# Delta block: where the modulation (ada) tile matmuls sit in the PE stream, with the PSUM tensor they share with the delta-rule products

A Trainium2 kernel in raw Bass, reviewed for correctness before it was run.

## The reference

~~~python
import math
import jax, jax.numpy as jnp
from jax import lax
import numpy as np
D_MODEL = 1024
BATCH = 1
SEQ = 256
DEPTH = 2
DEC_BATCH = 8
DEC_SEQ = 4
PAST_LEN = 2048
PAGE_SIZE = 128
MIX = D_MODEL
HEAD_DIM = 64
A_W = MIX // 4
B_W = (3 * MIX) // 8
C_W = MIX - A_W - B_W
A_DK = HEAD_DIM
A_DV = HEAD_DIM
A_HEADS = A_W // A_DV
B_BD = HEAD_DIM
B_BLOCKS = B_W // B_BD
C_DK = HEAD_DIM
C_DV = HEAD_DIM
C_HEADS = C_W // C_DV
LRU_C = 8.0
CONV_W = 4
CHUNK = 64
DN_CONV_CH = 2 * C_HEADS * C_DK + C_W
IN_SPLITS = (A_HEADS * A_DK, A_HEADS * A_DK, A_W, A_W, B_W, B_W,
             C_HEADS * C_DK, C_HEADS * C_DK, C_W, C_W, C_HEADS, C_HEADS)
N_IN = sum(IN_SPLITS)
PEER_HEADS = 8
PEER_DQ = 128
PEER_NKEYS = 128
PEER_TOPK = 16
PEER_N = PEER_NKEYS * PEER_NKEYS
PEER_BLOCK = 256
EPS = 1e-6
kernel_name = 'hymba_hgrn2_rglru_gdn_peer_step'
def rmsnorm(x, g):
    xf = x.astype(jnp.float32)
    y = xf * lax.rsqrt(jnp.mean(xf * xf, axis=-1, keepdims=True) + EPS)
    return (y * g.astype(jnp.float32)).astype(x.dtype)
def gated_head_norm(o, z, g):
    of = o.astype(jnp.float32)
    y = of * lax.rsqrt(jnp.mean(of * of, axis=-1, keepdims=True) + EPS)
    return y * g.astype(jnp.float32) * jax.nn.silu(z.astype(jnp.float32))
def l2norm(x):
    return x * lax.rsqrt(jnp.sum(x * x, axis=-1, keepdims=True) + EPS)
def causal_conv(x, buf, w, b=None):
    xp = jnp.concatenate([buf.astype(x.dtype), x], axis=1)
    L = x.shape[1]
    y = xp[:, 0:L] * w[0]
    for k in range(1, CONV_W):
        y = y + xp[:, k:k + L] * w[k]
    if b is not None:
        y = y + b
    return y, xp[:, -(CONV_W - 1):]
def chunk_len(L):
    return CHUNK if L % CHUNK == 0 else L
def to_chunks(x, C):
    B, L = x.shape[:2]
    x = x.reshape((B, L // C, C) + x.shape[2:])
    if x.ndim == 5:
        return jnp.transpose(x, (1, 0, 3, 2, 4))
    return jnp.transpose(x, (1, 0, 3, 2))
def from_chunks(o):
    nc, B, H, C, d = o.shape
    return jnp.transpose(o, (1, 0, 3, 2, 4)).reshape(B, nc * C, H, d)
def hgrn2_chunked(q, k, v, log_f, S0):
    C = chunk_len(q.shape[1])
    mask = jnp.tril(jnp.ones((C, C), bool))[:, :, None]
    def step(S, inp):
        qc, kc, vc, lf = inp
        G = jnp.cumsum(lf, axis=2)
        Gl = G[:, :, -1]
        o_inter = jnp.einsum('bhik,bhkv->bhiv', qc * jnp.exp(G), S)
        diff = G[:, :, :, None, :] - G[:, :, None, :, :]
        decay = jnp.exp(jnp.where(mask, diff, -jnp.inf))
        A = jnp.einsum('bhik,bhjk,bhijk->bhij', qc, kc, decay)
        o = o_inter + jnp.einsum('bhij,bhjv->bhiv', A, vc)
        S = S * jnp.exp(Gl)[..., None] + jnp.einsum('bhjk,bhjv->bhkv', kc * jnp.exp(Gl[:, :, None, :] - G), vc)
        return S, o
    S, o = lax.scan(step, S0, (to_chunks(q, C), to_chunks(k, C), to_chunks(v, C), to_chunks(log_f, C)))
    return from_chunks(o), S
def delta_chunked(q, k, v, beta, g, S0):
    C = chunk_len(q.shape[1])
    strict = jnp.tril(jnp.ones((C, C), bool), -1)
    incl = jnp.tril(jnp.ones((C, C), bool))
    eye = jnp.eye(C, dtype=jnp.float32)
    def step(S, inp):
        qc, kc, vc, bc, gc = inp
        G = jnp.cumsum(gc, axis=-1)
        eG = jnp.exp(G)
        diff = G[..., :, None] - G[..., None, :]
        dec_s = jnp.exp(jnp.where(strict, diff, -jnp.inf))
        dec_i = jnp.exp(jnp.where(incl, diff, -jnp.inf))
        M = eye + bc[..., :, None] * jnp.einsum('bhik,bhjk->bhij', kc, kc) * dec_s
        rhs = bc[..., None] * (vc - eG[..., None] * jnp.einsum('bhik,bhkv->bhiv', kc, S))
        E = lax.linalg.triangular_solve(M, rhs, left_side=True, lower=True)
        qk = jnp.einsum('bhik,bhjk->bhij', qc, kc) * dec_i
        o = eG[..., None] * jnp.einsum('bhik,bhkv->bhiv', qc, S) + jnp.einsum('bhij,bhjv->bhiv', qk, E)
        Gl = G[..., -1]
        S = jnp.exp(Gl)[..., None, None] * S + jnp.einsum('bhjk,bhjv->bhkv', kc * jnp.exp(Gl[..., None] - G)[..., None], E)
        return S, o
    S, o = lax.scan(step, S0, (to_chunks(q, C), to_chunks(k, C), to_chunks(v, C), to_chunks(beta, C), to_chunks(g, C)))
    return from_chunks(o), S
def rglru_scan(a, b, h0):
    b = b.at[:, 0].add(a[:, 0] * h0)
    def comb(l, r):
        return (l[0] * r[0], r[0] * l[1] + r[1])
    _, h = lax.associative_scan(comb, (a, b), axis=1)
    return h, h[:, -1]
def split_cols(z):
    offs = [int(o) for o in np.cumsum(IN_SPLITS)[:-1]]
    return jnp.split(z, offs, axis=-1)
def mixer(h, st, lb, p):
    f32 = jnp.float32
    Bsz, L, _ = h.shape
    dt = h.dtype
    z = h @ p['w_in']
    aq, af, ai, ag, bx, by, cq, ck, cv, cz, cb, ca = split_cols(z)
    f = lb + (1.0 - lb) * jax.nn.sigmoid(af.astype(f32))
    qa = (jax.nn.silu(aq.astype(f32)) * A_DK ** -0.5).reshape(Bsz, L, A_HEADS, A_DK)
    ka = (1.0 - f).reshape(Bsz, L, A_HEADS, A_DK)
    lfa = jnp.log(f).reshape(Bsz, L, A_HEADS, A_DK)
    va = ai.astype(f32).reshape(Bsz, L, A_HEADS, A_DV)
    oa, S_a = hgrn2_chunked(qa, ka, va, lfa, st[0].astype(f32))
    oa = gated_head_norm(oa, ag.reshape(Bsz, L, A_HEADS, A_DV), p['a_norm_g']).reshape(Bsz, L, A_W).astype(dt)
    xc, buf_b = causal_conv(bx, st[2], p['lru_conv_w'], p['lru_conv_b'])
    xcf = xc.astype(f32)
    xblk = xcf.reshape(Bsz, L, B_BLOCKS, B_BD)
    r = jax.nn.sigmoid(jnp.einsum('blnd,nde->blne', xblk, p['lru_wa'].astype(f32)).reshape(Bsz, L, B_W) + p['lru_ba'])
    ig = jax.nn.sigmoid(jnp.einsum('blnd,nde->blne', xblk, p['lru_wx'].astype(f32)).reshape(Bsz, L, B_W) + p['lru_bx'])
    log_a = -LRU_C * r * jax.nn.softplus(-p['lru_L'].astype(f32))
    a = jnp.exp(log_a)
    bt = jnp.sqrt(-jnp.expm1(2.0 * log_a)) * ig * xcf
    hs, hT = rglru_scan(a, bt, st[1].astype(f32))
    ob = (hs * jax.nn.gelu(by.astype(f32))).astype(dt)
    qkv, buf_c = causal_conv(jnp.concatenate([cq, ck, cv], axis=-1), st[4], p['dn_conv_w'])
    qkv = jax.nn.silu(qkv.astype(f32))
    qc, kc, vc = jnp.split(qkv, [C_HEADS * C_DK, 2 * C_HEADS * C_DK], axis=-1)
    qc = l2norm(qc.reshape(Bsz, L, C_HEADS, C_DK)) * C_DK ** -0.5
    kc = l2norm(kc.reshape(Bsz, L, C_HEADS, C_DK))
    vc = vc.reshape(Bsz, L, C_HEADS, C_DV)
    beta = jax.nn.sigmoid(cb.astype(f32))
    gdec = -jnp.exp(p['dn_A_log'].astype(f32)) * jax.nn.softplus(ca.astype(f32) + p['dn_dt_bias'])
    oc, S_c = delta_chunked(qc, kc, vc, beta, gdec, st[3].astype(f32))
    oc = gated_head_norm(oc, cz.reshape(Bsz, L, C_HEADS, C_DV), p['dn_norm_g']).reshape(Bsz, L, C_W).astype(dt)
    out = jnp.concatenate([oa, ob, oc], axis=-1) @ p['w_out']
    new_st = (S_a.astype(st[0].dtype), hT.astype(st[1].dtype), buf_b.astype(st[2].dtype),
              S_c.astype(st[3].dtype), buf_c.astype(st[4].dtype))
    return out, new_st
def peer(h, wq, k1, k2, u, v):
    Bsz, L, D = h.shape
    T = Bsz * L
    nblk = -(-T // PEER_BLOCK)
    hb = jnp.pad(h.reshape(T, D), ((0, nblk * PEER_BLOCK - T), (0, 0))).reshape(nblk, PEER_BLOCK, D)
    half = PEER_DQ // 2
    def blk(xb):
        q = (xb @ wq).reshape(-1, PEER_HEADS, 2, half)
        s1 = jnp.einsum('thd,nd->thn', q[:, :, 0], k1)
        s2 = jnp.einsum('thd,nd->thn', q[:, :, 1], k2)
        v1, i1 = lax.top_k(s1, PEER_TOPK)
        v2, i2 = lax.top_k(s2, PEER_TOPK)
        cand = (v1[..., :, None] + v2[..., None, :]).reshape(-1, PEER_HEADS, PEER_TOPK * PEER_TOPK)
        cidx = (i1[..., :, None] * PEER_NKEYS + i2[..., None, :]).reshape(-1, PEER_HEADS, PEER_TOPK * PEER_TOPK)
        sc, pos = lax.top_k(cand, PEER_TOPK)
        idx = jnp.take_along_axis(cidx, pos, axis=-1)
        gw = jax.nn.softmax(sc.astype(jnp.float32), axis=-1)
        act = jax.nn.gelu(jnp.einsum('thkd,td->thk', jnp.take(u, idx, axis=0), xb).astype(jnp.float32))
        return jnp.einsum('thk,thkd->td', (gw * act).astype(xb.dtype), jnp.take(v, idx, axis=0))
    y = lax.map(blk, hb).reshape(-1, D)[:T]
    return y.reshape(Bsz, L, D)
def trunk(x, c, states, stk, lb_all, final_norm_g):
    new = [[] for _ in range(5)]
    for l in range(DEPTH):
        p = {name: arr[l] for name, arr in stk.items()}
        mod = jax.nn.silu(c) @ p['w_ada'] + p['b_ada']
        sh1, sc1, gt1, sh2, sc2, gt2 = jnp.split(mod, 6, axis=-1)
        h = rmsnorm(x, p['norm1_g']) * (1.0 + sc1[:, None]) + sh1[:, None]
        mo, st = mixer(h, tuple(s[l] for s in states), lb_all[l], p)
        x = x + gt1[:, None] * mo
        h = rmsnorm(x, p['norm2_g']) * (1.0 + sc2[:, None]) + sh2[:, None]
        x = x + gt2[:, None] * peer(h, p['peer_wq'], p['peer_k1'], p['peer_k2'], p['peer_u'], p['peer_v'])
        for j in range(5):
            new[j].append(st[j])
    y = rmsnorm(x, final_norm_g)
    return y, [jnp.stack(n) for n in new]
def setup_inputs(seed: int = 0) -> dict:
    key = jax.random.key(seed)
    ks = iter(jax.random.split(key, 48))
    f32 = jnp.float32
    def nrm(shape, s):
        return jax.random.normal(next(ks), shape, f32) * s
    a0 = jax.random.uniform(next(ks), (DEPTH, B_W), f32, 0.9, 0.999)
    sa = a0 ** (1.0 / LRU_C)
    dtv = jnp.exp(jax.random.uniform(next(ks), (DEPTH, C_HEADS), f32, math.log(1e-3), math.log(0.1)))
    return {
        'x_prompt': nrm((BATCH, SEQ, D_MODEL), 1.0),
        'x_sample': nrm((DEC_BATCH, DEC_SEQ, D_MODEL), 1.0),
        'state_hgrn': nrm((DEPTH, DEC_BATCH, A_HEADS, A_DK, A_DV), 0.5),
        'state_lru_h': nrm((DEPTH, DEC_BATCH, B_W), 0.5),
        'state_lru_conv': nrm((DEPTH, DEC_BATCH, CONV_W - 1, B_W), 1.0),
        'state_dn': nrm((DEPTH, DEC_BATCH, C_HEADS, C_DK, C_DV), 0.3),
        'state_dn_conv': nrm((DEPTH, DEC_BATCH, CONV_W - 1, DN_CONV_CH), 1.0),
        'c_prompt': nrm((BATCH, D_MODEL), 1.0),
        'c_sample': nrm((DEC_BATCH, D_MODEL), 1.0),
        'w_ada': nrm((DEPTH, D_MODEL, 6 * D_MODEL), 0.5 * D_MODEL ** -0.5),
        'b_ada': nrm((DEPTH, 6 * D_MODEL), 0.01),
        'norm1_g': 1.0 + nrm((DEPTH, D_MODEL), 0.01),
        'norm2_g': 1.0 + nrm((DEPTH, D_MODEL), 0.01),
        'w_in': nrm((DEPTH, D_MODEL, N_IN), D_MODEL ** -0.5),
        'lb_param': nrm((DEPTH, A_HEADS * A_DK), 0.1),
        'a_norm_g': 1.0 + nrm((DEPTH, A_DV), 0.01),
        'lru_conv_w': nrm((DEPTH, CONV_W, B_W), CONV_W ** -0.5),
        'lru_conv_b': nrm((DEPTH, B_W), 0.01),
        'lru_wa': nrm((DEPTH, B_BLOCKS, B_BD, B_BD), B_BD ** -0.5),
        'lru_ba': nrm((DEPTH, B_W), 0.01),
        'lru_wx': nrm((DEPTH, B_BLOCKS, B_BD, B_BD), B_BD ** -0.5),
        'lru_bx': nrm((DEPTH, B_W), 0.01),
        'lru_L': jnp.log(sa) - jnp.log1p(-sa),
        'dn_conv_w': nrm((DEPTH, CONV_W, DN_CONV_CH), CONV_W ** -0.5),
        'dn_A_log': jnp.log(jax.random.uniform(next(ks), (DEPTH, C_HEADS), f32, 1.0, 16.0)),
        'dn_dt_bias': dtv + jnp.log(-jnp.expm1(-dtv)),
        'dn_norm_g': 1.0 + nrm((DEPTH, C_DV), 0.01),
        'w_out': nrm((DEPTH, MIX, D_MODEL), MIX ** -0.5),
        'peer_wq': nrm((DEPTH, D_MODEL, PEER_HEADS * PEER_DQ), D_MODEL ** -0.5),
        'peer_k1': nrm((DEPTH, PEER_NKEYS, PEER_DQ // 2), (PEER_DQ // 2) ** -0.5),
        'peer_k2': nrm((DEPTH, PEER_NKEYS, PEER_DQ // 2), (PEER_DQ // 2) ** -0.5),
        'peer_u': nrm((DEPTH, PEER_N, D_MODEL), D_MODEL ** -0.5),
        'peer_v': nrm((DEPTH, PEER_N, D_MODEL), PEER_HEADS ** -0.5),
        'final_norm_g': 1.0 + nrm((D_MODEL,), 0.01),
    }
def reference(x_prompt, x_sample, state_hgrn, state_lru_h, state_lru_conv, state_dn, state_dn_conv,
              c_prompt, c_sample, w_ada, b_ada, norm1_g, norm2_g, w_in, lb_param, a_norm_g,
              lru_conv_w, lru_conv_b, lru_wa, lru_ba, lru_wx, lru_bx, lru_L,
              dn_conv_w, dn_A_log, dn_dt_bias, dn_norm_g, w_out,
              peer_wq, peer_k1, peer_k2, peer_u, peer_v, final_norm_g):
    stk = dict(w_ada=w_ada, b_ada=b_ada, norm1_g=norm1_g, norm2_g=norm2_g, w_in=w_in,
               a_norm_g=a_norm_g, lru_conv_w=lru_conv_w, lru_conv_b=lru_conv_b,
               lru_wa=lru_wa, lru_ba=lru_ba, lru_wx=lru_wx, lru_bx=lru_bx, lru_L=lru_L,
               dn_conv_w=dn_conv_w, dn_A_log=dn_A_log, dn_dt_bias=dn_dt_bias, dn_norm_g=dn_norm_g,
               w_out=w_out, peer_wq=peer_wq, peer_k1=peer_k1, peer_k2=peer_k2,
               peer_u=peer_u, peer_v=peer_v)
    lbs = jax.nn.softmax(lb_param.astype(jnp.float32), axis=0)
    lb_all = jnp.cumsum(lbs, axis=0) - lbs[0]
    sample_states = (state_hgrn, state_lru_h, state_lru_conv, state_dn, state_dn_conv)
    prompt_states = tuple(jnp.zeros((DEPTH, BATCH) + s.shape[2:], s.dtype) for s in sample_states)
    y_prompt, pst = trunk(x_prompt, c_prompt, prompt_states, stk, lb_all, final_norm_g)
    y_sample, sst = trunk(x_sample, c_sample, sample_states, stk, lb_all, final_norm_g)
    p_hgrn, p_lru_h, p_lru_conv, p_dn, p_dn_conv = pst
    s_hgrn, s_lru_h, s_lru_conv, s_dn, s_dn_conv = sst
    return (y_prompt, y_sample, p_hgrn, p_lru_h, p_lru_conv, p_dn, p_dn_conv,
            s_hgrn, s_lru_h, s_lru_conv, s_dn, s_dn_conv)
_drawn_inputs = setup_inputs
def setup_inputs(seed=0):
    import zlib
    import numpy as np
    out = dict(_drawn_inputs(seed))
    spreads = {}
    factors = {'norm1_g': 3.355,
     'norm2_g': 34.157,
     'a_norm_g': 43.443,
     'lru_ba': 40.606,
     'lru_bx': 31.147,
     'dn_norm_g': 36.712,
     'final_norm_g': 31.381,
     'lru_conv_b': 5.018}
    for name, (base, spread) in spreads.items():
        noise = np.random.default_rng([zlib.crc32(name.encode()), seed]).standard_normal(out[name].shape)
        drawn = base * np.exp(spread * noise) if base else spread * noise
        out[name] = __import__('jax').numpy.asarray(drawn.astype(out[name].dtype))
    for name, factor in factors.items():
        out[name] = (out[name] * factor).astype(out[name].dtype)
    return out
~~~

## The kernel before

This version failed with a data race:

~~~text
PsumBankConflict: PSUM bank conflict (core 0): DVE READ(ps_4) and the earlier PE WRITE(ps_4) both use PSUM bank 7, partitions 0-31, and nothing orders them: the earlier instruction is PE instruction #1311 and engine DVE is only synchronized with PE instructions through #1299. Two engines may not access one 2048-byte PSUM bank within the same 32-partition quadrant at the same time, reads included and whether or not their bytes overlap (here partitions 0-127 on PE and 0-127 on DVE): the bank is one single-ported RAM per partition and the hardware does not arbitrate. On trn2 the NEFF runs to completion and NRT reports TRAINIUM_NC_ERROR_TYPE_PSUM_COLLISION (NRT_EXEC_COMPLETED_WITH_ERR, code 1004), a colliding read can return corrupted data and a colliding Activation or DVE write is mostly dropped; measured for every pairing of a PE write, an Activation read or write and a DVE read or write in one block, clean across quadrants and across banks. Order the two with a semaphore wait, or put them on different banks. (neuron-cc's scheduler fences such pairs, in a pass concourse does not run; Tile serializes the accesses to each PSUM bank.)
Prior Instruction I-3009 :  PE Matmult out=[dt.float32@ps_4_set+905:[[1024, 128], [1, 9]]] in=[dt.float32@cond_set+27:[[72, 128], [1, 9]], dt.float32@ring_set+384:[[3072, 128], [1, 128]]] start_tensor_calc=False stop_tensor_calc=False tile_size=(128, 128) tile_position=(0, 0) 
[cut]
~~~

Parts that the change does not touch are left out, as marked.

~~~python
from contextlib import ExitStack, contextmanager
import concourse.bass as bass
from concourse import mybir
F32 = mybir.dt.float32
BF16 = mybir.dt.bfloat16
F32R = mybir.dt.float32r
U32 = mybir.dt.uint32
ALU = mybir.AluOpType
ACT = mybir.ActivationFunctionType
AX = mybir.AxisListType.X
ds = bass.ds
P = 128
D = 1024
KD = D // P
DEPTH = 2
NP = 256
NB, NS = 8, 4
NT = NP + NB * NS
EPS = 1e-6
HD = 64
CONV = 4
A_PAIRS, B_TILES, C_PAIRS = 2, 3, 3
C_HEADS = 6
HEADS, NKEYS, TOPK = 8, 128, 16
RING = 3
PARTS = 3
IN_TILES = 26
MODS = 6 * KD
LOCAL_ADA = [[*range(3 * KD, 4 * KD)], [*range(4 * KD, 5 * KD)]]
HGRN_ADA = [*range(2 * KD, 3 * KD), *range(5 * KD, 6 * KD), 0, 1]
DELTA_ADA = [*range(2, 2 * KD)]
DELTA_TURNS = (5, 5, 4)
T_IN = 0
T_BETA = T_IN + IN_TILES
T_LOCAL0 = T_BETA + 1
T_GATE = T_LOCAL0 + KD
T_LOCAL1 = T_GATE + 1
T_HGRN = T_LOCAL1 + KD
T_DELTA = T_HGRN + len(HGRN_ADA)
T_OUT = T_DELTA + len(DELTA_ADA)
T_QUERY = T_OUT + KD
T_U = T_QUERY + KD
T_V = T_U + NKEYS
TILES = T_V + NKEYS
SILU_Z = [0, 1, 6, 7, 23, 24, 25]
PLAIN_Z = [4, 5, 8, 9, 10, 14, 15, 16, 17, 18, 19, 20, 21, 22]
SIGM_Z = [2, 3]
GELU_Z = [11, 12, 13]
Z_ORDER = SILU_Z + PLAIN_Z + SIGM_Z + GELU_Z
XP = CONV - 1 + NP
XS = CONV - 1 + NS
XW = XP + NB * XS
YW = XW - (CONV - 1)
SS = NS + 1
SW = NP + NB * SS
SMALL = {}
# ... lines 57 to 64 left out
SMALL_W = _at
MIXC = {}
# ... lines 67 to 72 left out
MIXC_W = _at
KEEP_W = 3 * P + 1 + 3 * KD
OUTS = {}
# ... lines 76 to 80 left out
OUTS_W = _at
STATE_W = (A_PAIRS + C_PAIRS) * (1 + NB) * HD
# ... lines 83 to 117 left out
def signals(nc, names):
    with ExitStack() as ctx:
        sems = {n: ctx.enter_context(nc.semaphore(n)) for n in names.split()}
# ... lines 121 to 124 left out
class Memory:
    def __init__(self, nc, ctx):
        def sb(name, shape, dtype=F32):
            return ctx.enter_context(nc.sbuf_tensor(name, shape, dtype))
# ... lines 129 to 146 left out
        self.loaded = [ctx.enter_context(nc.semaphore(f"tile_loaded{i}")) for i in range(RING)]
        self.done = [ctx.enter_context(nc.semaphore(f"tile_done{i}")) for i in range(RING)]
# ... lines 149 to 254 left out
def ada_tile(pe, m, t, out):
    m.wait_tile(pe, t)
    for k in range(KD):
        mm = pe.matmul(out, m.tile(t)[:, k, :], m.cond[:, k, :], start=(k == 0), stop=(k == KD - 1))
    return mm.then_inc(m.done[t % RING], 1)
def mod_cols(ps_mod, first, n):
    return ps_mod[:, 9 * first:9 * (first + n)]
def add_bias(link, m, first, end, psum, bias=None):
# ... lines 263 to 269 left out
def setup_block(nc, m, stream, x_in, c_in, keep_in):
    TURNS = 4
    names = "cond_loaded keep_loaded x_loaded cond_ready step mod_summed"
    with signals(nc, names) as s, signals(nc, " ".join(f"ada_loaded{g}" for g in range(TURNS))) as loaded, \
            nc.psum_tensor("ps_first", [P, 512], F32) as ps, nc.Block() as block:
# ... lines 275 to 277 left out
        def _(sp):
            sp.dma_start(m.cond[:, :, :], c_in).then_inc(s["cond_loaded"], 16)
            for g in range(TURNS):
                for i in range(share):
                    a = g * share + i
                    t = T_HGRN + HGRN_ADA.index(a) if a in HGRN_ADA else T_DELTA + DELTA_ADA.index(a)
                    sp.dma_start(tiles[:, a, :], stream[DEPTH - 1, t, :, :]).then_inc(loaded[f"ada_loaded{g}"], 16)
                if g == 0:
# ... lines 286 to 295 left out
        def _(pe):
            pe.wait_ge(s["cond_ready"], 1)
            for a in range(2 * KD):
                if a % share == 0:
                    pe.wait_ge(loaded[f"ada_loaded{a // share}"], 16 * share)
                for k in range(KD):
                    mm = pe.matmul(mod_cols(ps, a, 1), tiles[:, a, k * P:(k + 1) * P], m.cond[:, k, :],
                                   start=(k == 0), stop=(k == KD - 1))
            mm.then_inc(s["mod_summed"], 1)
        @block.vector
        def _(v):
            link = Chain(v, s["step"])
            v.wait_ge(s["keep_loaded"], 16)
            v.wait_ge(s["mod_summed"], 1)
            add_bias(link, m, 0, 2 * KD, mod_cols(ps, 0, 2 * KD), m.first_bias)
            norm_gain(link, m, 0, m.first_norm)
def project_block(nc, m, l, hr, stream, small_in, mixc_in, state_in):
    names = ("small_loaded mixc_loaded states_loaded squares_ready sums_ready root_ready "
             "h_ready step z_out pads_ready hi_ready lo_ready parts_used h_hi h_lo")
    with signals(nc, names) as s, nc.psum_tensor("ps_z", [P, 4, 512], F32) as ps_z, \
            nc.psum_tensor("ps_sum", [P, 512], F32) as ps_sum, nc.Block() as block:
# ... lines 317 to 381 left out
        def _(pe):
# ... lines 383 to 394 left out
            w = m.tile(T_BETA)
# ... lines 396 to 400 left out
def local_block(nc, m, l, stream, ps_mod):
    names = ("step act_step conv_b conv_c xb_ready gates_out soft_in soft_exp decay_ready a_ready root_in root_ready "
             "qkv_ready qk_squares qk_sums qk_root qk_inverse qk_spread resets_ready outs_ready")
    with signals(nc, names) as s, nc.psum_tensor("ps_q", [P, 7, 512], F32) as ps, nc.Block() as block:
# ... lines 405 to 429 left out
        def _(pe):
            for i, c in enumerate(LOCAL_ADA[0]):
                ada_tile(pe, m, T_LOCAL0 + i, mod_cols(ps_mod, c, 1))
            m.wait_tile(pe, T_GATE)
            pe.wait_ge(s["xb_ready"], 2)
# ... lines 435 to 440 left out
            def more(first, end):
                for i in range(first, end):
                    ada_tile(pe, m, T_LOCAL1 + i, mod_cols(ps_mod, LOCAL_ADA[1][i], 1))
            more(0, 5)
            pe.wait_ge(s["qk_squares"], 1)
# ... lines 446 to 558 left out
def hgrn_block(nc, m, l, stream, ps_mod):
    C = 8
    BLOCKS = NP // C
    TB = P // C
    TOK = ((0, P), (P, P), (NP, NB * NS))
    names = ("step pool_step lb_ready lb_out f_ready gates_ready qt_ready pairs_ready sums_ready kt_ready turned "
             "kt_out values_done vm_ready u_ready u_out scan_ready inter_ready products_ready")
    with signals(nc, names) as s, nc.psum_tensor("ps_sums", [P, 3, 512], F32) as ps_sums, \
            nc.psum_tensor("ps_outer", [P, 4, 512], F32) as ps_outer, nc.Block() as block:
# ... lines 568 to 605 left out
        def _(sp):
            load_many(sp, m, stream, l, T_HGRN + RING, T_DELTA + RING)
        @block.scalar
        def _(act):
# ... lines 610 to 654 left out
        def _(pe):
# ... lines 656 to 662 left out
            def more(first, end):
                for i in range(first, end):
                    ada_tile(pe, m, T_HGRN + i, mod_cols(ps_mod, HGRN_ADA[i], 1))
            more(0, 2)
            distance(0)
# ... lines 668 to 681 left out
                return pe.matmul(ps_sums[rows, pair, t:t + n], state[rows], qt[rows, pair, t:t + n], start=True, stop=True)
            def read_states(turn):
                pe.wait_ge(s["scan_ready"], turn + 1)
                for b in range(turn * TB // 2 + 1, min((turn + 1) * TB // 2 + 1, BLOCKS)):
                    for pair in range(A_PAIRS):
                        for r in range(2):
                            mm = inter(pair, r, C * b, C, after[:, pair, b - 1, :])
                return mm
            for turn in range(4):
                tt = turn // 2
                pe.wait_ge(s["vm_ready"], turn + 1)
                for pair in range(A_PAIRS):
                    n = 2 * turn + pair
                    if n >= 4:
                        pe.wait_ge(s["u_out"], n - 3)
                    for r in range(2):
                        rows = slice(r * HD, (r + 1) * HD)
                        mm = pe.matmul(ps_outer[rows, n % 4, :], ktt[:, tt, pair, rows],
                                       vm[:, turn % 2, 2 * pair + r, :, :], start=True, stop=True)
                    mm.then_inc(s["u_ready"], 1)
                if turn == 0:
                    pe.wait_ge(s["qt_ready"], 1)
                    pe.wait_ge(s["values_done"], 1)
                    for b in range(NB):
                        for pair in range(A_PAIRS):
                            for r in range(2):
                                inter(pair, r, NP + NS * b, NS, m.state0[:, pair, b, :])
                if turn >= 2:
                    read_states(turn - 2)
                    more(9 + 2 * turn, 11 + 2 * turn)
            more(17, len(HGRN_ADA))
            read_states(2)
            pe.wait_ge(s["vm_ready"], 5)
            pe.wait_ge(s["u_out"], 8)
            for pair in range(A_PAIRS):
                for r in range(2):
                    rows = slice(r * HD, (r + 1) * HD)
                    mm = pe.matmul(ps_outer[rows, pair, :], ktt[0:NB * NS, 2, pair, rows], vm[0:NB * NS, 0, 2 * pair + r, :, :],
                                   start=True, stop=True)
            mm.then_inc(s["u_ready"], 1)
            mm = read_states(3)
            mm.then_inc(s["inter_ready"], 1)
        @block.vector
        def _(ve):
            link = Chain(ve, s["step"])
            ve.tensor_tensor(lb, m.par("lb")[:, A_PAIRS:2 * A_PAIRS], m.par("lb")[:, 0:A_PAIRS], ALU.subtract).then_inc(
                s["lb_ready"], 1)
            ve.wait_ge(s["lb_out"], 1)
            link(ve.tensor_scalar(lb, lb, m.par("lb_on"), None, ALU.mult))
            link(ve.tensor_scalar(omlb, lb, -1.0, 1.0, ALU.mult, ALU.add))
            for pair in range(A_PAIRS):
                link(ve.tensor_scalar(gate[1][:, pair, :], m.zact[:, 2 + pair, :], omlb[:, pair:pair + 1],
                                      lb[:, pair:pair + 1], ALU.mult, ALU.add))
            link(ve.tensor_scalar(key[:, :, :], gate[1][:, :, :], -1.0, 1.0, ALU.mult, ALU.add))
            ve.sem_inc(s["f_ready"], 1)
            link(ve.tensor_scalar(q[:, :, :], m.zact[:, 0:2, :], HD ** -0.5, None, ALU.mult))
            def pairs(d):
                if d >= 2:
                    ve.wait_ge(s["pairs_ready"], d - 1)
                for sample in kinds(d):
                    n = length(sample)
                    dst = compact((pair_s if sample else pair_p)[:, d % 2, :], sample, d)
                    if d == 0:
                        link(ve.tensor_tensor(dst, blocks(q, sample, 0, n), blocks(key, sample, 0, n), ALU.mult))
                    else:
                        link(ve.tensor_tensor(dst, blocks(q, sample, d, n), blocks(gate[d], sample, d, n), ALU.mult))
                        link(ve.tensor_tensor(dst, dst, blocks(key, sample, 0, n - d), ALU.mult))
                ve.sem_inc(s["products_ready"], 1)
            def values(d):
                ve.wait_ge(s["sums_ready"], d + 1)
                for sample in kinds(d):
                    n = length(sample)
                    a = compact(sums(d, sample, A_PAIRS * (NB * (NS - d) if sample else BLOCKS * (C - d))), sample, d)
                    if d == 0:
                        link(ve.tensor_tensor(blocks(o, sample, 0, n), a, blocks(v, sample, 0, n), ALU.mult))
                    else:
                        tmp = compact(prod_s if sample else prod_p, sample, d)
                        link(ve.tensor_tensor(tmp, a, blocks(v, sample, 0, n - d), ALU.mult))
                        link(ve.tensor_tensor(blocks(o, sample, d, n), blocks(o, sample, d, n), tmp, ALU.add))
            pairs(0)
            pairs(1)
            values(0)
            link(ve.tensor_copy(start0[:, :, :], gate[1][:, :, :]))
            link(ve.memset(start1[:, :, :], 0.0))
            for sample in (False, True):
                link(ve.memset(blocks(start0, sample, 0, 1), 0.0))
                link(ve.tensor_copy(blocks(start1, sample, 0, 1), blocks(gate[1], sample, 0, 1)))
            ve.tensor_tensor_scan(flat(since), flat(start0), flat(start1), 0.0, ALU.mult, ALU.add).then_inc(
                s["gates_ready"], 1)
            for d in range(2, C):
                pairs(d)
                values(d - 1)
            values(C - 1)
            ve.sem_inc(s["values_done"], 1)
            for turn in range(4):
                ve.wait_ge(s["u_ready"], 2 * turn + 2)
                for j in range(TB // 2):
                    b = turn * TB // 2 + j
                    for pair in range(A_PAIRS):
                        new, add = after[:, pair, b, :], ps_outer[:, (2 * turn + pair) % 4, j * HD:(j + 1) * HD]
                        if b == 0:
                            i = ve.tensor_copy(new, add)
                        else:
                            i = ve.scalar_tensor_tensor(new, after[:, pair, b - 1, :],
                                                        since[:, pair, C * b + C - 1:C * b + C], add, ALU.mult, ALU.add)
                        link(i)
                ve.sem_inc(s["scan_ready"], 1)
                ve.sem_inc(s["u_out"], 2)
            ve.wait_ge(s["u_ready"], 9)
            for pair in range(A_PAIRS):
                new = m.states[:, pair, 1:, :]
                last = blocks(since, True, NS - 1, NS)[:, pair, :, :].broadcast_to([P, NB, HD])
                link(ve.tensor_tensor(new, m.state0[:, pair, :, :], last, ALU.mult))
                link(ve.tensor_tensor(new, new, ps_outer[:, pair, :].rearrange("p (b v) -> p b v", b=NB), ALU.add))
            ve.wait_ge(s["inter_ready"], 1)
            link(ve.tensor_tensor(o[:, :, C:], o[:, :, C:], ps_sums[:, 0:A_PAIRS, C:NT], ALU.add))
            m.wait_done(ve, T_DELTA - 1)
            add_bias(link, m, 0, 2, mod_cols(ps_mod, 0, 2))
            add_bias(link, m, 2 * KD, MODS, mod_cols(ps_mod, 2 * KD, 4 * KD))
            norm_gain(link, m, 1)
def flat(ap):
    return ap.rearrange("p a b -> p (a b)")
def delta_block(nc, m, l, stream):
    GROUPS = ((0, P, 0), (P, P, 1), (NP, NB * NS, 2))
    names = ("step act_step ps_a ps_b ps_c ps_d gcol_out eg_ready kb_ready raw_ready pair_free x_ready x_out tu_ready "
             "tu_done kd_ps kd_out r_ps r_out e_ps e_out o_ps s_ps s_out a_free em_ready dt_ready dte_ready gp_ready "
             "glast_ready glast_exp scaled masked kd_mul r_sum nk_masked")
    H = C_HEADS
    with signals(nc, names) as s, nc.psum_tensor("ps_1", [P, 1024], F32) as ps1, \
            nc.psum_tensor("ps_2", [P, 1024], F32) as ps2, nc.psum_tensor("ps_3", [P, 1024], F32) as ps3, \
            nc.psum_tensor("ps_4", [P, 1024], F32) as ps4, nc.Block() as block:
        f = Area(m.big, m.after_local)
        def by_group(tiles):
            return [f.take(tiles, n) for _, n, _ in GROUPS]
        gcol = f.take(3, H)
        dt = f.take(H, P)
        gp = f.take(C_PAIRS, P)
        eg = by_group(C_PAIRS)
        gl = f.take(C_PAIRS, P)
        kb = f.take(C_PAIRS, P)
        vb = by_group(C_PAIRS)
        nke = by_group(C_PAIRS)
        qe = by_group(C_PAIRS)
        kd = by_group(C_PAIRS)
        ntm = by_group(H)
        ptm = by_group(H)
        tm = by_group(H)
        um = by_group(H)
        emb = Area(m.big, f.at).take(H, NB, HD)
        xm = f.take(2, H, P)
        cm = f.take(2, H, P)
        kdt = f.take(3, H, HD)
        rm = f.take(H, HD)
        em = f.take(H, HD)
        nkm = f.take(C_PAIRS, NB, NB * NS)
        state = f.take(C_PAIRS, HD)
        def head(ap, h, n):
            r = (h % 2) * HD
            return ap[r:r + HD, h // 2, 0:n]
        def at(ap, h, width, n):
            c = (h % 2) * 512 + (h // 2) * width
            return ap[:, c:c + n]
        def heads(ap, width, n):
            return ap.rearrange("p (r q c) -> p q r c", r=2, c=width)[:, 0:C_PAIRS, :, 0:n]
        def by_pair(ap):
            return ap.rearrange("p (q r) c -> p q r c", r=2)
        def half(ap, r, n):
            return ap.rearrange("p (r q c) -> p r q c", r=2, c=P)[r * HD:(r + 1) * HD, r, 0:C_PAIRS, 0:n]
        def levels(n):
            return 7 if n == P else 2
        mod4 = ps4[:, 512 + C_PAIRS * P:512 + C_PAIRS * P + 9 * len(DELTA_ADA)]
        @block.sync
        def _(sp):
            load_many(sp, m, stream, l, T_DELTA + RING, T_OUT + RING)
        @block.tensor
        def _(pe):
            for g, (t0, n, tt) in enumerate(GROUPS):
                tri = m.mix("tri") if n == P else m.mix("tri_s")
                if g:
                    pe.wait_ge(s["gp_ready"], g)
                    pe.wait_ge(s["kb_ready"], g)
                    pe.wait_ge(s["masked"], g)
                for h in range(H):
                    pe.matmul(at(ps1, h, P, n), m.decay[0:n, tt, h:h + 1].broadcast_to([n, P]), tri[0:n, 0:n],
                              start=True, stop=True)
                pe.matmul(ps3[0:n, 0:H], tri[0:n, 0:n], m.decay[0:n, tt, :], start=True, stop=True)
                for h in range(H):
                    mm = pe.matmul(at(ps2, h, P, n), m.beta[0:n, tt, h:h + 1].broadcast_to([n, P]),
                                   m.ident[0:n, 0:n], start=True, stop=True)
                mm.then_inc(s["ps_a"], 1)
                pe.wait_ge(s["kb_ready"], g + 1)
                pe.wait_ge(s["gcol_out"], g + 1)
                for h in range(H):
                    k = head(m.qkv[:, 3:6, t0:t0 + n], h, n)
                    pe.matmul(at(ps3, h, P, n)[0:n], k, head(kb, h, n), start=True, stop=True)
                    mm = pe.matmul(at(ps4, h, P, n)[0:n], k, head(m.qkv[:, 0:3, t0:t0 + n], h, n), start=True, stop=True)
                mm.then_inc(s["raw_ready"], 1)
                for i in range(sum(DELTA_TURNS[:g]), sum(DELTA_TURNS[:g + 1])):
                    ada_tile(pe, m, T_DELTA + i, mod_cols(mod4, i, 1))
            pe.wait_ge(s["masked"], 3)
            turn = 0
            last_turn = [None, None]
            for g0 in ((0, 1), (2,)):
                for lv in range(levels(GROUPS[g0[0]][1])):
                    for b, g in enumerate(g0):
                        n = GROUPS[g][1]
                        px, pt = (ps1, ps2) if b == 0 else (ps3, ps4)
                        pe.wait_ge(s["scaled"], turn + 1)
                        if last_turn[b] is not None:
                            pe.wait_ge(s["tu_done"], last_turn[b] + 1)
                        last_turn[b] = turn
                        for r in range(2):
                            for h in range(r, H, 2):
                                mm = pe.matmul(at(px, h, P, n)[0:n], cm[0:n, b, h, 0:n], tm[g][0:n, h, 0:n], start=True, stop=True)
                            mm.then_inc(s["x_ready"], 1)
                        for r in range(2):
                            pe.wait_ge(s["x_out"], 2 * turn + r + 1)
                            for h in range(r, H, 2):
                                if lv < levels(n) - 1:
                                    pe.matmul(at(pt, h, P, n)[0:n], um[g][0:n, h, 0:n], xm[0:n, b, h, 0:n], start=True, stop=True)
                                mm = pe.matmul(at(px, h, P, n)[0:n], xm[0:n, b, h, 0:n], um[g][0:n, h, 0:n], start=True, stop=True)
                        mm.then_inc(s["tu_ready"], 1)
                        turn += 1
            for g, (t0, n, tt) in enumerate(GROUPS):
                pe.wait_ge(s["tu_done"], turn)
                if g:
                    pe.wait_ge(s["kd_out"], g)
                for h in range(H):
                    r = (h % 2) * HD
                    mm = pe.matmul(at(ps1, h, HD, HD)[0:n], head(kd[g][:, :, :], h, n), m.ident[r:r + HD, r:r + HD],
                                   start=True, stop=True)
                mm.then_inc(s["kd_ps"], 1)
            pe.wait_ge(s["nk_masked"], 1)
            for g, (t0, n, tt) in enumerate(GROUPS):
                if g == 0:
                    pe.wait_ge(s["kd_out"], 3)
                pe.wait_ge(s["s_out"], g + 1)
                for h in range(H):
                    r = (h % 2) * HD
                    out = at(ps2, h, HD, HD)[0:n]
                    pe.matmul(out, head(vb[g][:, :, :], h, n), m.ident[r:r + HD, r:r + HD], start=True, stop=False)
                    if n == P:
                        mm = pe.matmul(out, head(nke[g][:, :, :], h, n), state[r:r + HD, h // 2, :], start=False, stop=True)
                    else:
                        for b in range(NB):
                            mm = pe.matmul(out, nkm[r:r + HD, h // 2, b, :], m.state0[r:r + HD, A_PAIRS + h // 2, b, :],
                                           start=False, stop=(b == NB - 1))
                mm.then_inc(s["r_ps"], 1)
                pe.wait_ge(s["r_out"], g + 1)
                for h in range(H):
                    mm = pe.matmul(at(ps3, h, HD, HD)[0:n], um[g][0:n, h, 0:n], rm[0:n, h, :], start=True, stop=True)
                mm.then_inc(s["e_ps"], 1)
                pe.wait_ge(s["e_out"], g + 1)
                if g:
                    pe.wait_ge(s["act_step"], g)
                for h in range(H):
                    r = (h % 2) * HD
                    out = ps4[r:r + HD, (h // 2) * P:(h // 2) * P + n]
                    pe.matmul(out, em[0:n, h, :], ptm[g][0:n, h, 0:n], start=True, stop=False)
                    if n == P:
                        mm = pe.matmul(out, state[r:r + HD, h // 2, :], head(qe[g][:, :, :], h, n), start=False, stop=True)
                    else:
                        for b in range(NB):
                            mm = pe.matmul(out[:, NS * b:NS * b + NS], m.state0[r:r + HD, A_PAIRS + h // 2, b, :],
                                           head(qe[g][:, :, :], h, n)[:, NS * b:NS * b + NS], start=False, stop=(b == NB - 1))
                mm.then_inc(s["o_ps"], 1)
                if n == P:
                    for h in range(H):
                        r = (h % 2) * HD
                        mm = pe.matmul(ps1[r:r + HD, (h // 2) * HD:(h // 2 + 1) * HD], kdt[0:n, g, h, :], em[0:n, h, :],
                                       start=True, stop=True)
                    mm.then_inc(s["s_ps"], 1)
                else:
                    pe.wait_ge(s["em_ready"], 1)
                    for h in range(H):
                        r = (h % 2) * HD
                        bank = (ps1[:, 0:512], ps1[:, 512:1024], ps2[:, 0:512])[h // 2]
                        mm = pe.matmul(bank[r:r + HD, :], kdt[0:n, g, h, :], emb[0:n, h, :, :], start=True, stop=True)
                    mm.then_inc(s["s_ps"], 1)
        @block.scalar
        def _(act):
            for g, (t0, n, tt) in enumerate(GROUPS):
                act.wait_ge(s["ps_a"], g + 1)
                for r in range(2):
                    i = act.activation(gp[r * HD:(r + 1) * HD, :, 0:n], half(ps1, r, n), ACT.Copy)
                i.then_inc(s["gp_ready"], 1)
                act.wait_ge(s["gp_ready"], g + 1)
                act.activation(eg[g][:, :, 0:n], gp[:, :, 0:n], ACT.Exp).then_inc(s["eg_ready"], 1)
                act.wait_ge(s["dt_ready"], g + 1)
                act.activation(dt[0:n, :, 0:n], dt[0:n, :, 0:n], ACT.Exp).then_inc(s["dte_ready"], 1)
                act.wait_ge(s["glast_ready"], g + 1)
                act.activation(gl[:, :, 0:n], gl[:, :, 0:n], ACT.Exp).then_inc(s["glast_exp"], 1)
                act.wait_ge(s["kd_mul"], g + 1)
            turn = 0
            for g0 in ((0, 1), (2,)):
                for lv in range(levels(GROUPS[g0[0]][1])):
                    for b, g in enumerate(g0):
                        n = GROUPS[g][1]
                        px = ps1 if b == 0 else ps3
                        for r in range(2):
                            act.wait_ge(s["x_ready"], 2 * turn + r + 1)
                            act.activation(by_pair(xm[0:n, b, :, 0:n])[:, :, r, :], heads(px, P, n)[0:n, :, r, :],
                                           ACT.Copy).then_inc(s["x_out"], 1)
                        turn += 1
            for g, (t0, n, tt) in enumerate(GROUPS):
                act.wait_ge(s["kd_ps"], g + 1)
                act.activation(by_pair(kdt[0:n, g, :, :]), heads(ps1, HD, HD)[0:n], ACT.Copy).then_inc(s["kd_out"], 1)
            for g, (t0, n, tt) in enumerate(GROUPS):
                act.wait_ge(s["r_ps"], g + 1)
                act.activation(by_pair(rm[0:n, :, :]), heads(ps2, HD, HD)[0:n], ACT.Copy).then_inc(s["r_out"], 1)
                act.wait_ge(s["e_ps"], g + 1)
                if g:
                    act.wait_ge(s["s_ps"], g)
                act.activation(by_pair(em[0:n, :, :]), heads(ps3, HD, HD)[0:n], ACT.Copy).then_inc(s["e_out"], 1)
                act.wait_ge(s["o_ps"], g + 1)
                i = act.activation(m.mixed[:, 5:8, t0:t0 + n],
                                   ps4[:, 0:3 * P].rearrange("p (q c) -> p q c", q=3)[:, :, 0:n], ACT.Copy)
                i.then_inc(s["act_step"], 1)
                act.wait_ge(s["act_step"], g + 1)
        @block.vector
        def _(v):
            link = Chain(v, s["step"])
            for g, (t0, n, tt) in enumerate(GROUPS):
                neg = m.mix("neg") if n == P else m.mix("neg_s")
                last = n - 1
                v.wait_ge(s["ps_a"], g + 1)
                v.tensor_copy(gcol[0:n, g, :], ps3[0:n, 0:H]).then_inc(s["gcol_out"], 1)
                v.wait_ge(s["gcol_out"], g + 1)
                v.wait_ge(s["gp_ready"], g + 1)
                for h in range(H):
                    i = v.scalar_tensor_tensor(dt[0:n, h, 0:n], at(ps1, h, P, n)[0:n], gcol[0:n, g, h:h + 1],
                                               neg[0:n, 0:n], ALU.subtract, ALU.add)
                i.then_inc(s["dt_ready"], 1)
                for r in range(2):
                    rows = slice(r * HD, (r + 1) * HD)
                    link(v.tensor_tensor(kb[rows, :, 0:n], m.qkv[rows, 3:6, t0:t0 + n], half(ps2, r, n), ALU.mult))
                    link(v.tensor_tensor(vb[g][rows, :, 0:n], m.qkv[rows, 6:9, t0:t0 + n], half(ps2, r, n), ALU.mult))
                v.sem_inc(s["kb_ready"], 1)
                v.wait_ge(s["gp_ready"], g + 1)
                if n == P:
                    link(v.tensor_tensor(gl[:, :, 0:n], gp[:, :, last:n].broadcast_to([P, C_PAIRS, n]), gp[:, :, 0:n], ALU.subtract))
                else:
                    for q in range(C_PAIRS):
                        a = gp[:, q, 0:n].rearrange("p (b s) -> p b s", b=NB)
                        link(v.tensor_tensor(gl[:, q, 0:n].rearrange("p (b s) -> p b s", b=NB),
                                             a[:, :, NS - 1:NS].broadcast_to([P, NB, NS]), a, ALU.subtract))
                v.sem_inc(s["glast_ready"], 1)
                v.wait_ge(s["eg_ready"], g + 1)
                for q in range(C_PAIRS):
                    link(v.scalar_tensor_tensor(nke[g][:, q, 0:n], kb[:, q, 0:n], -1.0, eg[g][:, q, 0:n], ALU.mult, ALU.mult))
                link(v.tensor_tensor(qe[g][:, :, 0:n], m.qkv[:, 0:3, t0:t0 + n], eg[g][:, :, 0:n], ALU.mult))
                v.wait_ge(s["glast_exp"], g + 1)
                v.tensor_tensor(kd[g][:, :, 0:n], m.qkv[:, 3:6, t0:t0 + n], gl[:, :, 0:n], ALU.mult).then_inc(s["kd_mul"], 1)
                v.wait_ge(s["raw_ready"], g + 1)
                v.wait_ge(s["dte_ready"], g + 1)
                link(v.tensor_tensor(by_pair(ntm[g][0:n, :, 0:n]), heads(ps3, P, n)[0:n], by_pair(dt[0:n, :, 0:n]), ALU.mult))
                link(v.tensor_tensor(by_pair(ptm[g][0:n, :, 0:n]), heads(ps4, P, n)[0:n], by_pair(dt[0:n, :, 0:n]), ALU.mult))
                link(v.tensor_copy(tm[g][0:n, :, 0:n], spread(m.ident[0:n, 0:n], 1, H)))
                link(v.tensor_copy(um[g][0:n, :, 0:n], spread(m.ident[0:n, 0:n], 1, H)))
                v.sem_inc(s["masked"], 1)
            turn = 0
            order = []
            for g0 in ((0, 1), (2,)):
                for lv in range(levels(GROUPS[g0[0]][1])):
                    for b, g in enumerate(g0):
                        order.append((lv, b, g))
            def mask(turn):
                lv, b, g = order[turn]
                n = GROUPS[g][1]
                if turn >= 2:
                    v.wait_ge(s["x_ready"], 2 * (turn - 1 if order[turn - 1][1] != b else turn))
                link(v.tensor_tensor(cm[0:n, b, :, 0:n], ntm[g][0:n, :, 0:n],
                                     spread(m.mix("levels")[0:n, lv * P:lv * P + n], 1, H), ALU.mult))
                v.sem_inc(s["scaled"], 1)
            mask(0)
            mask(1)
            m.wait_done(v, T_OUT - 1)
            add_bias(link, m, 2, 2 * KD, mod4)
            norm_gain(link, m, 0)
            for turn, (lv, b, g) in enumerate(order):
                n = GROUPS[g][1]
                px, pt = (ps1, ps2) if b == 0 else (ps3, ps4)
                v.wait_ge(s["tu_ready"], turn + 1)
                if lv < levels(n) - 1:
                    link(v.tensor_tensor(by_pair(tm[g][0:n, :, 0:n]), by_pair(tm[g][0:n, :, 0:n]), heads(pt, P, n)[0:n], ALU.subtract))
                link(v.tensor_tensor(by_pair(um[g][0:n, :, 0:n]), by_pair(um[g][0:n, :, 0:n]), heads(px, P, n)[0:n], ALU.subtract))
                v.sem_inc(s["tu_done"], 1)
                if turn + 2 < len(order):
                    mask(turn + 2)
# ... lines 1071 to 1105 left out
def output_block(nc, m, l, hr, stream, small_out, state_out):
# ... lines 1107 to 1109 left out
    with signals(nc, names) as s, nc.psum_tensor("ps_w", [P, 8, 512], F32) as ps, nc.Block() as block:
# ... lines 1111 to 1160 left out
        def _(pe):
# ... lines 1162 to 1171 left out
            for n in range(KD):
                m.wait_tile(pe, T_OUT + n)
                w = m.tile(T_OUT + n)
# ... lines 1175 to 1182 left out
            for h in range(HEADS):
# ... lines 1184 to 1186 left out
                w = m.tile(T_QUERY + h)
# ... lines 1188 to 1190 left out
def experts_block(nc, m, l, hr, stream):
    TT = 96
    TURNS = NKEYS // RING
    HALF = TURNS * 5 // 8
    assert HALF * RING <= 80
    names = "step score_ps score_out found act_out hi_ready lo_ready parts_used"
    with signals(nc, names) as s, nc.psum_tensor("ps_s", [P, 2048], F32) as ps_s, \
            nc.psum_tensor("ps_u", [P, RING, 512], F32) as ps_u, nc.Block() as block:
# ... lines 1199 to 1290 left out
def gates_block(nc, m, l):
    TT = 96
    GROUP = 4
    TURN = 12
    SETS = TURN // GROUP
    TURNS = NT // TURN
    names = "step exp_ready gates_ready turned turned_out first_ready distance_ready square_ready second_ready gate_ps weighted"
    with signals(nc, names) as s, nc.sbuf_tensor("selT", [P, 3, NT], F32) as selT, \
            nc.sbuf_tensor("onehot", [P, 2, SETS, GROUP, P], F32) as onehot, nc.psum_tensor("ps_t", [P, 2, 512], F32) as ps_t, \
            nc.psum_tensor("ps_g", [P, SETS, GROUP, P], F32) as ps_g, nc.Block() as block:
# ... lines 1301 to 1378 left out
def combine_block(nc, m, l, stream):
    AHEAD = 3
    assert RING % AHEAD == 0 and PARTS == 3
    names = "step zeroed summed hi_ready lo_ready parts_used act_hi act_lo"
    with signals(nc, names) as s, nc.psum_tensor("ps_y", [P, 8, 512], F32) as ps, \
            nc.sbuf_tensor("act_parts", [P, AHEAD, 2, NT], F32R) as act_parts, \
            nc.sbuf_tensor("zeros", [P, NT], BF16) as zeros, \
            nc.sbuf_tensor("gated", [P, KD, NB * NS], F32) as tmp, nc.Block() as block:
# ... lines 1387 to 1442 left out
def final_block(nc, m, y_out):
    with signals(nc, "step squares_ready sums_ready root_ready y_ready saved") as s, \
            nc.psum_tensor("ps_f", [P, 512], F32) as ps, nc.Block() as block:
# ... lines 1446 to 1470 left out
def build(nc, stream, small_in, mixc_in, keep_in, state_in, x_in, c_in, y_out, small_out, state_out):
    with ExitStack() as ctx:
        m = Memory(nc, ctx)
        setup_block(nc, m, stream, x_in, c_in, keep_in)
        with nc.Fori(0, DEPTH) as l:
            with nc.sbuf_tensor("x_parts", [P, 2, KD, NT], F32R) as hr:
                project_block(nc, m, l, hr, stream, small_in, mixc_in, state_in)
            with nc.psum_tensor("ps_mod", [P, 512], F32) as ps_mod:
# ... lines 1479 to 1481 left out
            with nc.sbuf_tensor("h_parts", [P, 2, KD, NT], F32R) as hr:
# ... lines 1483 to 1490 left out
def host_layout(a):
# ... lines 1492 to 1498 left out
    ada[:, :2 * KD] = np.roll(ada[:, :2 * KD], -1, 0)
    for first, which in ((T_LOCAL0, LOCAL_ADA[0]), (T_LOCAL1, LOCAL_ADA[1]), (T_HGRN, HGRN_ADA), (T_DELTA, DELTA_ADA)):
        stream[:, first:first + len(which)] = ada[:, which]
    stream[:, T_IN:T_BETA] = cols(a["w_in"][:, :, :IN_TILES * P])[:, Z_ORDER]
# ... lines 1503 to 1557 left out
    const("batch_cols", np.tile((np.arange(NB)[:, None] == tok[None, :]).reshape(1, -1), (P, 1)))
# ... lines 1559 to 1565 left out
    keep = np.concatenate([np.eye(P), np.ones((P, P)), np.tile(np.arange(P), (P, 1)), np.full((P, 1), EPS), first], 1).astype(f)
# ... lines 1567 to 1574 left out
OUTPUTS = {"y": (P, KD, NT), "small_out": (DEPTH, P, OUTS_W), "state_out": (DEPTH, P, STATE_W)}
# ... lines 1576 to 1592 left out
def kernel(**inputs):
# ... lines 1594 to 1598 left out
    ins = [nc.dram_tensor(f"in_{k}", v.shape, F32, kind="ExternalInput").ap() for k, v in arrays.items()]
    outs = [nc.dram_tensor(f"out_{k}", v, F32, kind="ExternalOutput").ap() for k, v in OUTPUTS.items()]
# ... lines 1601 to 1604 left out
~~~

## The change

The delta block fills otherwise idle PE time with 14 modulation tiles, five, five and four per token group. Their results collect in spare columns of `ps_4`. The change issues each group's tiles just after the `ps_a` products and ahead of the raw key/query products. The modulation writes then fall before `raw_ready`, while VectorE is busy with `ps_1` to `ps_3`, and VectorE's masked read of `ps_4` follows all of them.

~~~diff
--- before.py
+++ after.py
@@ -868,17 +868,17 @@
                 for h in range(H):
                     mm = pe.matmul(at(ps2, h, P, n), m.beta[0:n, tt, h:h + 1].broadcast_to([n, P]),
                                    m.ident[0:n, 0:n], start=True, stop=True)
                 mm.then_inc(s["ps_a"], 1)
+                for i in range(sum(DELTA_TURNS[:g]), sum(DELTA_TURNS[:g + 1])):
+                    ada_tile(pe, m, T_DELTA + i, mod_cols(mod4, i, 1))
                 pe.wait_ge(s["kb_ready"], g + 1)
                 pe.wait_ge(s["gcol_out"], g + 1)
                 for h in range(H):
                     k = head(m.qkv[:, 3:6, t0:t0 + n], h, n)
                     pe.matmul(at(ps3, h, P, n)[0:n], k, head(kb, h, n), start=True, stop=True)
                     mm = pe.matmul(at(ps4, h, P, n)[0:n], k, head(m.qkv[:, 0:3, t0:t0 + n], h, n), start=True, stop=True)
                 mm.then_inc(s["raw_ready"], 1)
-                for i in range(sum(DELTA_TURNS[:g]), sum(DELTA_TURNS[:g + 1])):
-                    ada_tile(pe, m, T_DELTA + i, mod_cols(mod4, i, 1))
             pe.wait_ge(s["masked"], 3)
             turn = 0
             last_turn = [None, None]
             for g0 in ((0, 1), (2,)):
~~~

## The check

The check is the build for the chip, then a run in the instruction-level simulator with its race detector on. The run must end, and the outputs must be finite and agree with the reference within bounds. The ways it can end:

A. it passes
B. a data race: two accesses to the same memory (SBUF, PSUM or DRAM) that nothing orders, a PSUM bank conflict among them
C. a semaphore race: a wait that different increments can meet, or an increment or clear that is not ordered with a wait and can change what the wait sees
D. deadlock or hang: instructions wait on each other for ever, whether the build finds the cycle, the simulator stops, or the run times out
E. NaN or inf turns up in an output or on the way
F. wrong values: finite, but they differ from the reference by more than the check allows
G. a read of memory that was never written or still holds another tile's data, or an access out of bounds
H. the build refuses the kernel: no space, an operand or instruction that the hardware rules do not allow, or a check of the builder such as low-precision accumulation
I. the chip stops the program with an error

## The review, before the run

**The moved writes against the masked reads.** `mod4` is `ps4[:, 896:1022]`. That is the second bank of `ps_4`, bank 7 in the error message, and odd heads use columns 512 to 895 of the same bank.
- Within a group, the ada matmuls now precede the raw matmuls on PE, and `mm.then_inc(s["raw_ready"], 1)` sits on the last of those. VectorE reads `heads(ps4, P, n)` only after `v.wait_ge(s["raw_ready"], g + 1)`.
- For g = 1 and 2, `pe.wait_ge(s["masked"], g)` at the head of the trip places the ada writes after the previous group's `ptm` read. The reported conflict is closed on all three trips.

**Other banks during the ada matmuls.** VectorE and ScalarE touch only `ps_1` to `ps_3` between `ps_a` and `raw_ready`. VectorE's read of `ps_1` waits on `gp_ready`, so it does not meet ScalarE's read. The raw write to `ps_3` waits on `gcol_out`. Safe.

**Accumulation bits.** Each ada group is a complete start-to-stop run of eight matmuls with nothing interleaved. Later `start=True` matmuls in bank 7 clear bits, not data; the columns of the odd heads' products end at 896, and each ada tile has its own nine columns. The sums survive. Safe.

**Counts and deadlock.** `DELTA_TURNS` sums to 14, equal to `len(DELTA_ADA)`. Tile order and `done` increments are unchanged. The ada matmuls wait only on loads, and the loads wait on `done`, so no cycle through VectorE appears. Safe.

**The other reader of `mod4`.** After the group loop VectorE runs `mask(0)`, `mask(1)`, `m.wait_done(v, T_OUT - 1)`, then `add_bias(link, m, 2, 2 * KD, mod4)`. The `wait_done` orders this bank 7 read after the ada writes. What must be checked is the next PE write to bank 7.

That write is in turn 1 of the level loop (b = 1, g = 1, lv = 0), where `px, pt` are `ps3, ps4`. PE's waits on the way there are:
- `scaled >= 2`, satisfied by `mask(1)`, which comes before `add_bias`.
- `tu_done`: skipped, because `last_turn[1]` is None.
- `x_out >= 3` and `>= 4`, from ScalarE, which itself waits only on PE's `x_ready` in this loop.

Since lv = 0 < 6, PE then issues `pe.matmul(at(pt, h, P, n)[0:n], ...)`. For r = 1 and h = 1, 3, 5 this writes columns 512, 640 and 768 onward of `ps_4`: bank 7, partitions 0 to 127. None of those waits comes from a VectorE instruction at or after `add_bias`. The first signal after it is the `tu_done` of turn 0, and PE first asks for that at turn 2.

So VectorE's read of `mod4` and PE's turn 1 write share bank 7 and all four quadrants with no ordering. The bytes are disjoint, but the message for the earlier version says that does not matter, and the Trainium skill's page "PSUM — Partial Sum Buffer" says the same about a bank within a quadrant. Timing probably puts the short `add_bias` before turn 1, since PE must first do 18 matmuls in turn 0 and take two ScalarE copies. The detector reports missing synchronisation, however, not only overlap in time. The earlier version stopped before reaching this pair.

The hidden body of `add_bias` receives only VectorE's `link`, `m` and the PSUM view. PE's whole turn code is visible and has no matching wait, so the hidden lines are unlikely to close this.

**Rest of the level loop.** ScalarE copies bank r of `px`, and PE rewrites that bank only after `x_out` for that r. From turn 2, `tu_done` protects `px` and `pt`. Safe. The arithmetic is unchanged, so wrong values are unlikely.

**Least trusted place:** `add_bias(link, m, 2, 2 * KD, mod4)` against the turn 1 `pt` matmuls. Reading `mod4` before `mask(1)` raises `scaled`, or a PE wait on `tu_done >= 1` before turn 1's `pt` writes, would order it.

A 9%, B 84%, C 2%, D 1%, E 1%, F 1%, G 1%, H 0.5%, I 0.5%.

Forecast: B

## The result

The version failed with a data race.

~~~text
PsumBankConflict: PSUM bank conflict (core 0): PE WRITE(ps_4) and the earlier DVE READ(ps_4) both use PSUM bank 7, partitions 0-31, and nothing orders them: the earlier instruction is DVE instruction #351 and engine PE is only synchronized with DVE instructions through #350. Two engines may not access one 2048-byte PSUM bank within the same 32-partition quadrant at the same time, reads included and whether or not their bytes overlap (here partitions 0-127 on DVE and 0-127 on PE): the bank is one single-ported RAM per partition and the hardware does not arbitrate. On trn2 the NEFF runs to completion and NRT reports TRAINIUM_NC_ERROR_TYPE_PSUM_COLLISION (NRT_EXEC_COMPLETED_WITH_ERR, code 1004), a colliding read can return corrupted data and a colliding Activation or DVE write is mostly dropped; measured for every pairing of a PE write, an Activation read or write and a DVE read or write in one block, clean across quadrants and across banks. Order the two with a semaphore wait, or put them on different banks. (neuron-cc's scheduler fences such pairs, in a pass concourse does not run; Tile serializes the accesses to each PSUM bank.)
Prior Instruction I-4017 : DVE TensorTensor wait:S[tile_done0]>=26 out=[dt.float32@mod_set+18:[[432, 128], [1, 126]]] in=[dt.float32@ps_4_set+896:[[1024, 128], [1, 126]], dt.float32@small_set+18:[[591, 128], [1, 14], [0, 9]]] op=AluOpType.add  update:S[step]++1
Current Instruction I-3219 :  PE Matmult wait:S[x_out]>=4 out=[dt.float32@ps_4_set+512:[[1024, 128], [1, 128]]] in=[dt.float32@big_set+31321:[[36864, 128], [1, 128]], dt.float32@big_set+29593:[[36864, 128], [1, 128]]] start_tensor_calc=True stop_tensor_calc=True tile_size=(128, 128) tile_position=(0, 0) 
~~~

## The repair

A later version passed the same check. Against the failing version:

~~~diff
--- before.py
+++ after.py
@@ -1048,22 +1048,22 @@
             def mask(turn):
                 lv, b, g = order[turn]
                 n = GROUPS[g][1]
                 if turn >= 2:
                     v.wait_ge(s["x_ready"], 2 * (turn - 1 if order[turn - 1][1] != b else turn))
                 link(v.tensor_tensor(cm[0:n, b, :, 0:n], ntm[g][0:n, :, 0:n],
                                      spread(m.mix("levels")[0:n, lv * P:lv * P + n], 1, H), ALU.mult))
                 v.sem_inc(s["scaled"], 1)
             mask(0)
-            mask(1)
             m.wait_done(v, T_OUT - 1)
             add_bias(link, m, 2, 2 * KD, mod4)
             norm_gain(link, m, 0)
+            mask(1)
             for turn, (lv, b, g) in enumerate(order):
                 n = GROUPS[g][1]
                 px, pt = (ps1, ps2) if b == 0 else (ps3, ps4)
                 v.wait_ge(s["tu_ready"], turn + 1)
                 if lv < levels(n) - 1:
                     link(v.tensor_tensor(by_pair(tm[g][0:n, :, 0:n]), by_pair(tm[g][0:n, :, 0:n]), heads(pt, P, n)[0:n], ALU.subtract))
                 link(v.tensor_tensor(by_pair(um[g][0:n, :, 0:n]), by_pair(um[g][0:n, :, 0:n]), heads(px, P, n)[0:n], ALU.subtract))
                 v.sem_inc(s["tu_done"], 1)
                 if turn + 2 < len(order):
~~~

## Which parts matter

Each of these was run through the same check:

- only the part of the repair at lines 1057 to 1057 (from `mask(1)`) of the failing version: produced NaN or inf ("NonfiniteError: ps_3 has 2715 nan elements, 2.7618408203125%")
- only the part of the repair at lines 1061 to 1061 (from `for turn, (lv, b, g) in enumerate(order):`) of the failing version: failed with a data race ("RaceCondition: Single-core race (core 0) / READ(big) without proper synchronization with prior op WRITE(big) which is DVE instruction #353, but this READ is only synchronized with DVE instructions through #350. / Prior Instruction I-4021 : DVE TensorTensor wait:S[step]>=45 out=[dt.float32@big_set+32729:[[36864, 128], [1, 768]]] in=[dt.float32@big_set+24281:[[36864, 128], [1, 768]], dt.float32@big_set+128:[[36864, 128], [0, 6], [1, 128]]] op=AluOpType.mult  update:S[step]++1")

## Why

**The fault.** `mod4` is `ps4[:, 512 + C_PAIRS * P:...]`, which is columns 896 to 1021 of `ps_4`. That is the second bank of the tensor, bank 7 in the message. Odd heads use columns 512 to 895 of the same bank.

After its group loop VectorE runs, in this order:

1. `mask(0)` raises `scaled` to 1.
2. `mask(1)` raises `scaled` to 2.
3. `m.wait_done(v, T_OUT - 1)`.
4. `add_bias(link, m, 2, 2 * KD, mod4)` reads bank 7.

In turn 1 of the level loop (b = 1, g = 1, lv = 0) PE uses `ps3, ps4`. It waits on `scaled` at 2, which step 2 already satisfies. It skips `tu_done`, because `last_turn[1]` is still None. Before the odd-head writes it waits on `x_out` at 2·1 + 1 + 1 = 4, which comes from ScalarE. It then writes `at(pt, 1, P, n)`, starting at column 512 of `ps_4`. No wait on this path is met by a VectorE instruction at or after step 4.

**The message matches.** The prior instruction reads `ps_4_set+896`, 126 columns = 14 tiles × 9, on VectorE. The current one waits `S[x_out]>=4` and writes `ps_4_set+512`. The read is DVE #351 and PE is synchronized only through #350, which fits `mask(1)` as PE's last link to VectorE.

**The change itself.** Moving the ada tiles ahead of the raw products ordered their writes before `raw_ready`, and the conflict first reported does not appear in this run. The lines of the new conflict are the same in the version before. That run had stopped earlier, at a VectorE read of `ps_4` against an ada write to column 905, so it never showed this second pair.

**The repair.** It moves `mask(1)` below `add_bias` and `norm_gain`. The increment that takes `scaled` to 2 now follows the read, so `pe.wait_ge(s["scaled"], turn + 1)` at turn 1 orders the bank 7 writes after it. Of the two masks turn 0 needs only `mask(0)`, and it writes `ps1, ps2`, so it may still run beside `add_bias`. This cures the fault: the read and the write get a real semaphore order, and the later version passed.

**The parts.** Both hunks are one move, and neither works alone.

- Deleting `mask(1)` alone leaves `cm` for b = 1 unfilled at turn 1. `mask(2)`, issued at the end of VectorE's turn 0, brings `scaled` to 2 in its place, so PE multiplies what `cm` happens to hold. That fits the NaN in `ps_3`, the `px` of turn 1 and of the later b = 1 turns; the message does not say in which turn it arose. It would also leave 15 increments for 16 turns, a hang that the run did not reach.
- Adding the second call alone makes `mask(1)` run twice. The first still lets PE into turn 1. The second, DVE #353, rewrites `cm` for b = 1 while PE may read it. The offsets agree: the failing matmul's operand at 31321 is `xm[1, 1]`, which puts `cm[1]` at 32729, the printed output. That race stopped the run, so it says nothing about the bank conflict.

**Not settled.** Whether `norm_gain` had to precede `mask(1)` was not run. It is not given the PSUM view, so the bank order should need only `add_bias` first.

## On a chip

If the two accesses overlap in time, the chip would raise `PSUM_COLLISION`, end with status 1004 and could return corrupted data to the bias read; this rests on the skill page "PSUM — Partial Sum Buffer", which measured such pairs even at disjoint columns. Nothing shown says they do overlap: PE issues turn 0's 18 matmuls and turn 1's first twelve, with ScalarE copies between, before this write, so `add_bias` may usually finish first by timing alone.

## The review in hindsight

The review forecast B and named the exact pair. The deciding step was following the other reader of `mod4` past the edited lines to "the next PE write to bank 7", then listing PE's waits on the way to turn 1. It found `scaled` at 2 satisfied before `add_bias`, `tu_done` skipped, and `x_out` supplied by ScalarE. The failing instruction's `wait:S[x_out]>=4` and column 512 are what it worked out.

It also separated likely timing from proven order: it expected `add_bias` to win in practice and still forecast a report. Its first suggested fix, reading `mod4` before `mask(1)` raises `scaled`, is the repair that passed. Its alternative, a PE wait on `tu_done` before turn 1's `pt` writes, was not run.

One small imprecision: its timing remark counts only turn 0's 18 matmuls and two copies. Turn 1's first six `px` matmuls, the six matmuls of its r = 0 half and its own two copies also come before the write at `x_out` 4. This does not affect the conclusion.

## What to carry to other kernels

When a fix orders one pair of accesses to a PSUM bank, list every other reader and writer of that bank and check the next access on each side, because a run that stops at the first conflict says nothing about later ones. For each wait, ask which instruction on the other engine satisfies it and whether that instruction comes after the access to be protected; a signal raised before the read does not order the read. Look hardest at the first trips of a loop, where a guard such as `if last_turn[b] is not None` skips the wait that protects later trips. Moving a call that raises a counted semaphore is one change: leaving out either half breaks the count or the data it guards.
